# A change to a kernel

A Trainium2 kernel in Tile. Each change is traced through the code before it is run; then its result is given, and at the end why.

## The inputs

From the reference program:

~~~python
D_MODEL = 1024
BATCH = 1
SEQ = 512
DEPTH = 1
CHUNK = 64
QBLK = 128
N_MIXERS = 4
N_MEM = 256
ATT_HEADS = 16
ATT_HD = D_MODEL // ATT_HEADS
ML_HEADS = 4
ML_DK = D_MODEL // 2 // ML_HEADS
ML_DV = D_MODEL // ML_HEADS
GLA_HEADS = 4
GLA_DK = D_MODEL // 2 // GLA_HEADS
GLA_DV = D_MODEL // GLA_HEADS
GLA_RANK = 16
GLA_TAU = 16.0
XA_HEADS = 4
XA_HD = D_MODEL // XA_HEADS
D_FF = 2816
CONV_W = 3
DN_ALPHA = (2.0 * DEPTH) ** 0.25
DN_BETA = (8.0 * DEPTH) ** -0.25
LN_EPS = 1e-5
RMS_EPS = 1e-6
FOX_F_BIAS = 2.0
ML_F_BIAS = 3.0
SB_IN = 3 * D_MODEL
FOX_IN = 3 * D_MODEL + ATT_HEADS
ML_WIDTHS = [ML_HEADS * ML_DK, ML_HEADS * ML_DK, ML_HEADS * ML_DV, ML_HEADS * ML_DV, ML_HEADS, ML_HEADS]
GLA_WIDTHS = [GLA_HEADS * GLA_DK, GLA_HEADS * GLA_DK, GLA_HEADS * GLA_DV, GLA_HEADS * GLA_DV, GLA_RANK]
F32 = jnp.float32
HEAD_A = 64
N_HEADS_A = 8
C_A = N_HEADS_A * HEAD_A
R_DECAY = 64
R_ICLR = 64
R_VRES = 32
GN_EPS = HEAD_A * 1e-5
C_B = 512
C_C = 512
N_POOL_GROUPS = 4
def setup_inputs(seed=0):
    out = dict(first_inputs(seed))
    for name, value in second_inputs(seed + 1).items():
        if name != "x":
            out[name + "_2"] = value
    return out
def setup_inputs(seed=0):
    import zlib
    import numpy as np
    out = dict(_drawn_inputs(seed))
    spreads = {}
    factors = {'ffn_conv_b': 4.148,
     'rwkv_w_up_2': 28.766,
     'rwkv_a0_2': 4.333,
     'rwkv_k_k_2': 13.595,
     'rwkv_gn_b_2': 7.606,
     'rwkv_k_a_2': 2.693}
    for name, (base, spread) in spreads.items():
        noise = np.random.default_rng([zlib.crc32(name.encode()), seed]).standard_normal(out[name].shape)
        drawn = base * np.exp(spread * noise) if base else spread * noise
        out[name] = __import__('jax').numpy.asarray(drawn.astype(out[name].dtype))
    for name, factor in factors.items():
        out[name] = (out[name] * factor).astype(out[name].dtype)
    return out
~~~

## The kernel

This version passes the check below. Parts that the changes do not touch are left out, as marked.

~~~python
import math
import functools
from contextlib import ExitStack
import concourse.bass as bass
import concourse.tile as tile
from concourse import mybir
from concourse._compat import with_exitstack
from concourse.masks import make_identity
F32 = mybir.dt.float32
F32R = mybir.dt.float32r
I32 = mybir.dt.int32
AF = mybir.ActivationFunctionType
ALU = mybir.AluOpType
PSUM = bass.MemoryType.PSUM
P = 128
S = 512
D = 1024
KC = D // P
NT = S // P
M = 256
HD = 64
CH = 64
NCH = S // CH
NPAIR = 8
FF = 2816
NF = FF // P
ALPHA = 2.0 ** 0.25
LN_EPS = 1e-5
RMS_EPS = 1e-6
MAGIC = 0x5F3759DF
COLS = {}
_at = 0
for _n, _w in (("ffw0", 2 * NF), ("ffw1", 2 * NF), ("ffw2", 2 * NF), ("ffb", 2 * NF), ("mu", 17), ("w0", 4), ("a0", 4),
               ("k_k", 4), ("k_a", 4), ("r_k", 4), ("gn_w", 4), ("gn_b", 4), ("cw0", 4), ("cw1", 4), ("cw2", 4),
               ("pool_scale", 4), ("inv", 16)):
    COLS[_n] = _at
    _at += _w
C0 = float(math.exp(-0.5))
GN_EPS = 64e-5
def f32(ap):
    return ap.bitcast(F32)
class Split:
    def __init__(self, hi, lo):
        self.hi, self.lo = hi, lo
WAIT = {
    "quant": 1550, "turn1": 9, "turn2": 6, "sn0": 1, "sn1": 4, "sn2": 3, "sn3": 3, "st0": 5, "st1": 4, "st2": 5, "st3": 4,
    "gate": 4, "p1": 2, "p2": 5, "p3": 4, "p4": 3, "ac": 2, "tk": 2, "inv": 1, "invn": 2, "pw0": 4, "pw1": 4,
    "pw2": 6, "pw3": 7, "mx": 4, "ysp": 1, "gl": 1, "xc": 10, "x1": 1, "x2": 2, "x3": 2, "so": 2, "mp": 2, "pp": 1,
    "ss": 2, "us": 3, "ye": 4, "yo": 3, "yt": 1, "at0": 1, "at1": 1, "at2": 1, "at3": 1, "at4": 1,
    "at5": 2, "mh0": 2, "mh1": 3, "mh2": 1, "mh3": 2, "mh4": 1, "mix": 2, "as7": 2, "qa": 1650, "as": 1,
}
@with_exitstack
def model_kernel(ctx: ExitStack, tc: tile.TileContext, a: dict, out: bass.AP, dbg: dict):
    nc = tc.nc
    stop = dbg.get("stop")
    V, G, A, T = nc.vector, nc.gpsimd, nc.scalar, nc.tensor
    ctx.enter_context(tc.manual_schedule())
    const = ctx.enter_context(tc.tile_pool(name="const", bufs=1))
    wp = ctx.enter_context(tc.tile_pool(name="wp", bufs=1))
    big = ctx.enter_context(tc.tile_pool(name="big", bufs=1))
    sm = ctx.enter_context(tc.tile_pool(name="sm", bufs=1))
    psp = ctx.enter_context(tc.tile_pool(name="psp", bufs=1, space=PSUM))
    ALLS = slice(None)
    tok = lambda t: slice(t * P, (t + 1) * P)
    rows = lambda c: slice(32 * c, 32 * c + 32)
    hrow = lambda e: slice(HD * e, HD * e + HD)
    c3 = lambda x: x.rearrange("p (c t) -> p c t", t=CH)
    def bank(tag, name, shape=None):
        return psp.tile(shape or [P, S], F32, tag=tag, bufs={"g": 3, "a": 2, "b": 2, "c": 1}[tag], name=name)
    def bigt(name, shape, dt=F32R):
        return big.tile(shape, dt, tag="B", bufs=5, name=name)
    def big_split(name, shape):
        return Split(bigt(name + "h", shape), bigt(name + "l", shape))
    def sub(s, *idx):
        return Split(s.hi[idx], s.lo[idx])
    units = []
    spare_units = set()
    loaded, conved, taken, ringed, freed = [0], [0], [0], [0], [0]
    raws, ready, spare = {}, {}, []
    RAW, CONV = 2, 4
    raw_of = [lambda: wp.tile([P, 1024], F32, tag="wr", bufs=RAW, name="wr")]
    ahead, lo_ring = [3], [V]
    def w_load():
        i = loaded[0]
        if i >= len(units) or i >= conved[0] + RAW * len(raw_of):
            return False
        raws[i] = raw_of[i % len(raw_of)]()
        u = units[i]
        nc.sync.dma_start(raws[i] if len(u.shape) == 2 else raws[i].rearrange("p (k m) -> p k m", m=M), u)
        loaded[0] += 1
        return True
    def w_conv():
        i = conved[0]
        if i >= loaded[0]:
            return False
        if i in spare_units:
            if not spare:
                return False
            w = spare.pop(0)
            lo_of = V
        elif ringed[0] >= freed[0] + CONV:
            return False
        else:
            w = Split(wp.tile([P, 1024], F32R, tag="wh", bufs=CONV, name="wh"),
                      wp.tile([P, 1024], F32R, tag="wl", bufs=CONV, name="wl"))
            ringed[0] += 1
            lo_of = lo_ring[0]
        raw = raws.pop(i)
        A.copy(w.hi, raw)
        lo_of.tensor_tensor(w.lo, raw, f32(w.hi), ALU.subtract)
        ready[i] = w
        conved[0] += 1
        return True
    def w_take():
        i = taken[0]
        taken[0] += 1
        while i not in ready:
            w_load()
            if not w_conv():
                assert i in ready, "no room for the weights"
        return ready.pop(i)
    def w_done(n=1):
        freed[0] += n
    def pump():
        w_load()
        if conved[0] < taken[0] + ahead[0]:
            w_conv()
        w_load()
    def view(w, k, n):
        return Split(w.hi.rearrange("p (k n) -> p k n", k=k, n=n), w.lo.rearrange("p (k n) -> p k n", k=k, n=n))
    back = []
    clock = [0]
    wait = dict(WAIT, **dbg.get("wait", {}))
    quant = [wait["qa"]]
    def tick():
        for b in list(back):
            if b[1] > 0:
                b[1] -= 1
                continue
            try:
                b[1] = (next(b[0]) or 1) - 1
            except StopIteration:
                back.remove(b)
        pump()
    def drain():
        while back:
            tick()
    def until(done):
        while not done():
            tick()
    def beside(gen, wait=0):
        back.append([gen, wait])
    def together(*gens):
        left = [[g, 0] for g in gens]
        while left:
            for b in list(left):
                if b[1] > 0:
                    b[1] -= 1
                    continue
                try:
                    b[1] = (next(b[0]) or 1) - 1
                except StopIteration:
                    left.remove(b)
            if left:
                yield
    def mm(ps, l, r, start, stop):
        T.matmul(ps, l, r, start=start, stop=stop)
        clock[0] += max(r.shape[-1], 256) / 2.4
        if clock[0] >= quant[0]:
            clock[0] = 0
            return True
        return False
    def mm3(ps, pairs, start=True, stop=True, ticks=True):
        n = len(pairs)
        for z in range(3):
            for j, (l, r) in enumerate(pairs):
                due = mm(ps, (l.hi, l.hi, l.lo)[z], (r.hi, r.lo, r.hi)[z], start=start and z == 0 and j == 0,
                         stop=stop and z == 2 and j == n - 1)
                if due and ticks:
                    tick()
    def split_from(ps, hi, lo):
        A.copy(hi, ps)
        V.tensor_tensor(lo, ps, f32(hi), ALU.subtract)
    def split_to(x, hi, lo, eng=G):
        A.copy(hi, x)
        eng.tensor_tensor(lo, x, f32(hi), ALU.subtract)
        return Split(hi, lo)
    def gemm_T(ps, w, x, t0=0, t1=S):
        wv = view(w, KC, P)
        mm3(ps, [(sub(wv, ALLS, k), sub(x, ALLS, k, slice(t0, t1))) for k in range(KC)])
    def chunk(x, n=S, tag="g"):
        ps = bank(tag, "ps_chunk")
        gemm_T(ps[:, 0:n], w_take(), x, 0, n)
        w_done()
        return ps
    def chunks_by_halves(tags, x):
        pss = [bank(t, "ps_lead") for t in tags]
        ws = [w_take() for _ in tags]
        for ps, w in zip(pss, ws):
            gemm_T(ps[:, 0:256], w, x, 0, 256)
        def rest(ps, w):
            until(lambda: len(turned) == NT)
            gemm_T(ps[:, 256:S], w, x, 256, S)
            w_done()
            return ps
        return [functools.partial(rest, ps, w) for ps, w in zip(pss, ws)]
    def rsqrt(v, eps, fill=()):
        fill = list(fill)
        n = v.shape[1]
        new = lambda name: sm.tile([P, n], F32, tag=f"rs{n}", bufs=12, name=name)
        ve, nv, y, t = new("rs_v"), new("rs_n"), new("rs_y"), new("rs_t")
        V.tensor_scalar(ve, v, eps, None, ALU.add)
        V.tensor_scalar(nv, v, eps, -0.5, ALU.add, ALU.mult)
        V.tensor_scalar(y.bitcast(I32), ve.bitcast(I32), -0.5, float(MAGIC), ALU.mult, ALU.add)
        for _ in range(3):
            if n == 1:
                V.scalar_tensor_tensor(t, y, nv, y, ALU.mult, ALU.mult)
            else:
                V.tensor_tensor(t, y, y, ALU.mult)
                V.tensor_tensor(t, t, nv, ALU.mult)
            if fill:
                fill.pop(0)()
            V.scalar_tensor_tensor(y, t, 1.5, y, ALU.add, ALU.mult)
            if fill:
                fill.pop(0)()
        while fill:
            fill.pop(0)()
        return y
    def col(name, j=0, n=1):
        o = COLS[name] + j
        return colp[:, o:o + n]
    def row_param(make, src, name):
        t = make(name, [P, D])
        nc.sync.dma_start(t, src.partition_broadcast(P))
        return t
    parts = [(0, 14), (14, 22)]
    KEEP_AT = NF - 2
    POOLS = (3, 2, 1, 0)
    def rows_units(name, *steps):
        for n, cs in steps:
            for c in cs:
                if n:
                    spare_units.add(len(units))
                units.append(a[name][n, c])
    MEM_AT = 6
    for hp in range(NPAIR):
        if hp == MEM_AT:
            for u in range(2):
                spare_units.add(len(units))
                units.append(a["memT"][4 * u:4 * u + 4].rearrange("k p m -> p k m"))
        qk = [a["w_qk"][hp], a["w_qk"][NPAIR + hp]]
        v = lambda g: [a["w_v"][g, 0], a["w_v"][g, 1]]
        units += qk + v(0) if hp == 0 else qk + v((hp + 1) // 2) if hp % 2 and hp < 7 else qk
    units += [a["w_xk"][c] for c in range(8)]
    rows_units("w_o", (0, range(4)), (1, range(4)))
    units += [a["w_xv"][n, c] for n in range(2) for c in range(4)]
    units += [a["w_xq"][c] for c in range(8)]
    rows_units("w_xo", (0, range(3)), (1, range(3)), (0, [3]), (1, [3]))
    for f0, f1 in parts:
        for c in range(f0, f1):
            if c == KEEP_AT:
                rows_units("w_dn", (1, range(f0 // 2, f1 // 2)))
            units += [a["w_ff"][j] for j in (c, NF + c)]
        if f1 == NF:
            rows_units("w_dn", (0, range(f0 // 2, f1 // 2)))
        else:
            units += [a["w_dn"][n, c] for n in range(2) for c in range(f0 // 2, f1 // 2)]
    units += [a["w_in"][16]]
    units += [a["w_in"][4 * n + p] for p in (0, 1) for n in range(3)]
    units += [a["w_in"][c + i] for i in range(4) for c in (21, 25, 17, 29)]
    merge_units = lambda n: [u for d in range(0, 8, 2)
                             for u in (a["w_in"][41 + 8 * n + d], a["w_br"][n, d // 2], a["w_in"][42 + 8 * n + d])]
    units += merge_units(1)
    units += [a["w_in"][4 * n + p] for p in (2, 3) for n in range(3)]
    units += [a["w_in"][c + i] for i in POOLS for c in (33, 37)]
    units += [a["w_in"][12 + p] for p in (0, 1)]
    units += merge_units(2)
    units += [a["w_in"][12 + p] for p in (2, 3)]
    units += [a["w_in"][41 + d] for d in range(KC)] + [a["w_br"][0, d] for d in range(4)]
    rows_units("w_out", (1, range(4)), (0, range(4)))
    xT = big_split("xT", [P, KC, S])
    yT = big_split("yT", [P, NPAIR, S])
    x_raw = {}
    at_ctx = ExitStack()
    at = at_ctx.enter_context(tc.tile_pool(name="at", bufs=1))
    def att(tag, bufs, name, shape=None, dt=F32):
        return at.tile(shape or [P, S], dt, tag=tag, bufs=bufs, name=name)
    def load_x(k):
        x_raw[k] = att("w", 5, "xr")
        nc.sync.dma_start(x_raw[k], a["xT"][k])
    def conv_x(k):
        xr = x_raw.pop(k)
        A.copy(xT.hi[:, k], xr)
        V.tensor_tensor(xT.lo[:, k], xr, f32(xT.hi[:, k]), ALU.subtract)
    om = const.tile([P, 17], F32, name="om")
    oka = const.tile([P, 4], F32, name="oka")
    bd1 = const.tile([P, 2, HD], F32, name="bd1")
    bd1r = const.tile([P, 2, HD], F32R, name="bd1r")
    wup = const.tile([P, 512], F32, name="wup")
    def small_constants():
        V.tensor_scalar(om, col("mu", 0, 17), -1.0, 1.0, ALU.mult, ALU.add)
        V.tensor_scalar(oka, col("k_a", 0, 4), -1.0, 1.0, ALU.mult, ALU.add)
        nc.sync.dma_start(wup[0:64], a["w_up"])
        nc.sync.dma_start(wup[64:128], a["a_up"])
        G.memset(bd1, 0.0)
        for e in range(2):
            G.memset(bd1[hrow(e), e], 1.0)
        G.tensor_copy(bd1r, bd1)
    raw2 = [wp.tile([P, 1024], F32, tag="wr", bufs=RAW, name="wr") for _ in range(2)]
    first = [Split(wp.tile([P, 1024], F32R, tag="wh", bufs=CONV, name="wh"),
                   wp.tile([P, 1024], F32R, tag="wl", bufs=CONV, name="wl")) for _ in range(2)]
    def first_load(c, o):
        nc.sync.dma_start(raw2[c][:, o], units[c][:, o])
    def first_conv(c, o):
        A.copy(first[c].hi[:, o], raw2[c][:, o])
        V.tensor_tensor(first[c].lo[:, o], raw2[c][:, o], f32(first[c].hi[:, o]), ALU.subtract)
    FIRST = [(0, slice(0, 256)), 0, (1, slice(0, 256)), 1, (0, slice(256, 1024)), 2, (1, slice(256, 1024)), 3, 4, 5, 6, 7]
    order = [f for f in FIRST if f not in (5, 6, 7)]
    for f in order:
        load_x(f) if isinstance(f, int) else first_load(*f)
    for f in FIRST:
        if isinstance(f, int):
            conv_x(f)
            if f + 5 < KC:
                load_x(f + 5)
        else:
            first_conv(*f)
    for n in (loaded, conved, ringed):
        n[0] = 2
    ready.update(enumerate(first))
    colp = const.tile([P, a["cols"].shape[1]], F32, name="colp")
    nc.sync.dma_start(colp, a["cols"])
    ident = const.tile([P, P], F32, name="ident")
    make_identity(nc, ident)
    masks = at.tile([P, 3, S], F32, name="masks")
    G.memset(masks, 0.0)
    for m, o in [(0, 0), (0, 384), (1, 384), (2, 128), (2, 384)]:
        G.affine_select(out=masks[:, m, o:o + P], in_=masks[:, m, o:o + P], pattern=[[-1, P]],
                        compare_op=ALU.is_gt, fill=1.0, base=0, channel_multiplier=1)
    def qk_tile(name):
        return att("qk", 7, name, dt=F32R)
    k_lo = [at.tile([P, S], F32R, name=f"kl{e}") for e in range(2)]
    for e in range(2):
        A.mul(k_lo[e][hrow(1 - e)], masks[hrow(1 - e), 0], 0.0)
    def gemm_q(ps=None):
        if ps is None:
            ps = chunk(xT)
        q = [qk_tile("q") for _ in range(2)]
        for e in range(2):
            A.copy(q[e][hrow(e)], ps[hrow(e)])
        for e in range(2):
            own = hrow(e)
            V.tensor_tensor(q[e][hrow(1 - e)], ps[own], f32(q[e][own]), ALU.subtract)
        return q
    def gemm_k(ps=None):
        if ps is None:
            ps = chunk(xT)
        k = [Split(qk_tile("kh"), lo) for lo in k_lo]
        for o in range(2):
            for e in range(2):
                A.copy(k[e].hi[hrow((e + o) % 2)], ps[hrow(e)])
        for e in range(2):
            own = hrow(e)
            V.tensor_tensor(k[e].lo[own], ps[own], f32(k[e].hi[own]), ALU.subtract)
        return k
    vws = []
    def gemm_v(vs, t):
        if not vws:
            vws.extend(view(w_take(), 4, 256) for _ in range(2))
        ps = bank("g", "ps_v", [P, 2, 2, HD])
        mm3(ps.rearrange("p a b d -> p (a b d)"),
            [(sub(xT, ALLS, k, tok(t)), sub(vws[k // 4], ALLS, k % 4)) for k in range(KC)])
        if t == NT - 1:
            vws.clear()
            w_done(2)
        v = att("v", 8, "v", [P, 2, 4, HD], F32R)
        A.copy(v[:, :, 0::3, :], ps)
        V.tensor_tensor(v[:, :, 1:3, :], ps, f32(v[:, :, 0::3, :]), ALU.subtract)
        vs.append(v)
    def attention(hp, q, k, vs):
        w, wT = {}, {}
        def scores(ps, e, i, o):
            n = (i + 1) * P
            for z, part in enumerate((k[e].hi, k[e].lo)):
                T.matmul(ps[:, o:o + n], q[e][:, tok(i)], part[:, 0:n], start=z == 0, stop=z == 1)
        def weights_of(pss, m):
            keep = att("keep", 2, "keep")
            n = S // len(pss)
            for j, ps in enumerate(pss):
                A.activation(keep[:, j * n:(j + 1) * n], ps[:, 0:n], AF.Sigmoid, scale=-0.125)
            r = att("r", 2, "r")
            V.tensor_tensor_scan(r[:, ::-1], keep[:, ::-1], masks[:, m, ::-1], 1.0, ALU.mult, ALU.max)
            t = att("w", 5, "w")
            G.tensor_tensor(t[:, 0:S - 1], r[:, 1:S], r[:, 0:S - 1], ALU.subtract)
            zero = {0: t[:, 127:512:384], 1: t[:, 511:512], 2: t[:, 255:512:256]}[m]
            G.memset(zero, 0.0)
            return t
        def group(parts):
            ps = bank("b", "ps_t", [P, 4, P])
            s = Split(att("wth", 5, "wth", dt=F32R), att("wtl", 5, "wtl", dt=F32R))
            for n, (e, i, j) in enumerate(parts):
                src, o = w[e, i]
                T.transpose(ps[:, n], src[:, o + j * P:o + (j + 1) * P], ident)
                wT.setdefault((e, j), (s, n))
            split_from(ps.rearrange("p a b -> p (a b)"), s.hi, s.lo)
        pss = [bank("a", "ps_s") for _ in range(2)]
# ... lines 407 to 422 left out
        def values(e):
            ps = bank("ca"[e], "ps_o")
            for j in range(4):
                s, n = wT[e, j]
                wid = (4 - j) * P
                lhs = vs[j][:, hp % 2, 2 * e:2 * e + 2, :].rearrange("p a d -> p (a d)")
                for z, part in enumerate((s.hi, s.lo)):
                    T.matmul(ps[:, j * P:S], lhs, part[:, n * P:n * P + wid],
                             start=(j == 0 and z == 0), stop=(j == 3 and z == 1))
            own, oth = hrow(e), hrow(1 - e)
            A.copy(tmp[own], ps[oth])
            V.tensor_tensor(y[own], ps[own], tmp[own], ALU.add)
# ... lines 435 to 446 left out
        split_to(y, yT.hi[:, hp], yT.lo[:, hp])
    memT = bigt("memT", [P, 2, KC, M])
    memT = Split(memT[:, 0], memT[:, 1])
    for u in range(2):
        spare.append(Split(*[x[:, 4 * u:4 * u + 4].rearrange("p k m -> p (k m)") for x in (memT.hi, memT.lo)]))
    vs = {0: [], 1: [], 2: [], 3: []}
    for hp in range(NPAIR):
# ... lines 454 to 462 left out
        else:
            pss = [bank("g", "ps_chunk") for _ in range(2)]
            ws = [view(w_take(), KC, P) for _ in range(2)]
            for c in range(KC):
                for ps, w in zip(pss, ws):
                    mm3(ps, [(sub(w, ALLS, c), sub(xT, ALLS, c))], start=c == 0, stop=c == KC - 1)
            w_done(2)
            q, k = gemm_q(pss[0]), gemm_k(pss[1])
        if hp == 0:
# ... lines 472 to 479 left out
    small_constants()
    quant[0] = wait["quant"]
    kT = bigt("kT", [P, 2, KC, M])
    kT = Split(kT[:, 0], kT[:, 1])
    hres = bigt("hres", [P, NT, D], F32)
    for t in range(NT):
        nc.sync.dma_start(hres[:, t], a["x"][t])
    for c in range(KC):
        ps = chunk(memT, M)
        split_from(ps[:, 0:M], kT.hi[:, c], kT.lo[:, c])
    drain()
    def dump(tiles):
        for k, t in enumerate(tiles):
            nc.sync.dma_start(out[k], t)
    if stop == "y1":
# ... lines 495 to 502 left out
    def half(t, n):
        return hres[:, t, n * 512:(n + 1) * 512]
    def row_stats(t, n):
        if n == 0:
            stats[t] = sm.tile([P, 2, 6], F32, tag="bn", bufs=4, name="bn")
        V.bn_stats(stats[t][:, n], half(t, n))
    def add_residual(ps, t, n, scale=ALPHA):
        if scale is None:
            V.tensor_tensor(half(t, n), half(t, n), ps, ALU.add)
        else:
            V.scalar_tensor_tensor(half(t, n), half(t, n), scale, ps, ALU.mult, ALU.add)
    def moments(t):
        mv = sm.tile([P, 2], F32, tag="mv", bufs=4, name="mv")
        V.bn_aggr(mv, stats[t])
        return mv
    def layer_norm(pool, t, g, b):
        mv = moments(t)
        tmp = pool.tile([P, D], F32, tag="lnt", bufs=1, name="lnt")
        def centred(o):
            o = slice(o, o + 256)
            V.scalar_tensor_tensor(tmp[:, o], hres[:, t, o], mv[:, 0:1], g[:, o], ALU.subtract, ALU.mult)
        rs = rsqrt(mv[:, 1:2], LN_EPS, [functools.partial(centred, o) for o in range(0, D, 256)])
        for n in range(2):
            cs = slice(512 * n, 512 * n + 512)
            V.scalar_tensor_tensor(half(t, n), tmp[:, cs], rs, b[:, cs], ALU.mult, ALU.add)
    def to_T(src, hT, t, c, diag=None):
        ps = bank("b", "ps_hT", [P, 4, P])
        for k in range(4):
            s = src[:, (4 * c + k) * P:(4 * c + k + 1) * P]
            if diag is None:
                T.transpose(ps[:, k], s, ident)
            else:
                T.matmul(ps[:, k], s, diag, start=True, stop=True)
        d = (ALLS, slice(4 * c, 4 * c + 4), tok(t))
        split_from(ps, hT.hi[d], hT.lo[d])
    PLAN = [((0, 1), 0, 0, 8), ((0,), 1, 0, 8), ((1,), 1, 0, 8)] + [((t,), n, 0, 8) for t in (2, 3) for n in range(2)]
    PLAN2 = [((0, 1), 0, 0, 8), ((2,), 0, 0, 8)] + [((t,), 1, 0, 8) for t in range(3)] + [((3,), n, 0, 8) for n in range(2)]
    def gemm_rows(x, finish, room, plan=PLAN, kept=()):
        ws = {}
        if room:
            spare.extend(room)
            ahead[0] = 4
        else:
            ws.update(kept)
        pss = {}
        for step in plan:
            if callable(step):
                step()
                continue
            ts, n, k0, k1 = step
            for k in range(k0, k1):
                if (n, k // 2) not in ws:
                    ws[n, k // 2] = view(w_take(), 2, 512)
                for t in ts:
                    if k == 0:
                        pss[t, n] = bank("g", "ps_rows")
                    mm3(pss[t, n], [(sub(x(k), ALLS, tok(t)), sub(ws[n, k // 2], ALLS, k % 2))], start=k == 0, stop=k == 7)
                if k % 2 and n == 0 and ts[-1] == 3:
                    w_done()
            if k1 == 8:
                for t in ts:
                    finish(t, n, pss.pop((t, n)))
        ahead[0] = 3
    def run_ahead(room):
        spare.extend(room)
        ahead[0] = 8
    def kept_units():
        return {(1, k): view(w_take(), 2, 512) for k in range(4)}
    def spare_in(h, l):
        h, l = (x.rearrange("p a b -> p (a b)").rearrange("p (u n) -> p u n", n=1024) for x in (h, l))
        return [Split(h[:, i], l[:, i]) for i in range(4)]
    turned = set()
    def turn(src, hT, t, diag=None):
        for c in range(2):
            to_T(src, hT(), t, c, diag)
            if c == 0:
                yield
        turned.add(t)
    xa_ctx = ExitStack()
    xa = xa_ctx.enter_context(tc.tile_pool(name="xa", bufs=1))
    def four(name, shape, dt=F32):
        return xa.tile(shape, dt, tag="four", bufs=2, name=name)
    gb1, gb = [], []
    xa_big = lambda name: xa.tile([P, KC, S], F32R, tag="hT", bufs=2, name=name)
    hT = Split(xa_big("h1Th"), xa_big("h1Tl"))
    def finish_norm(pool, gb, hT, turn_wait):
        def finish(t, n, ps):
            add_residual(ps, t, n)
            row_stats(t, n)
            if n == 1:
                layer_norm(pool, t, *gb)
                beside(turn(hres[:, t], hT, t), wait[turn_wait])
        return finish
    def eight(name, shape):
        return xa.tile(shape, F32R, tag="eight", bufs=2, name=name)
    gemm_rows(lambda k: sub(yT, ALLS, k), finish_norm(xa, gb1, lambda: hT, "turn1"),
              spare_in(eight("wxh", [P, 8, 512]), eight("wxl", [P, 8, 512])),
              PLAN2[:2] + [lambda: gb1.extend(row_param(four, a[n][0], n) for n in ("ln_g", "ln_b"))] + PLAN2[2:])
    vm = eight("vm", [P, 2, 2, D])
    vm = Split(vm[:, 0], vm[:, 1])
    for n in range(2):
        pss = [bank(t, "ps_v2") for t in ("gg", "gc")[n]]
        for k in range(KC):
# ... lines 606 to 609 left out
            if k % 2:
                w_done()
        for m in range(2):
            d = (ALLS, m, slice(n * 512, (n + 1) * 512))
# ... lines 614 to 620 left out
    def memory_head(h):
        pT = Split(four("pTh", [P, 2, S], F32R), four("pTl", [P, 2, S], F32R))
        prs = []
        for t0 in (0, 2):
# ... lines 625 to 628 left out
            mx, nm, sums, ri = (sm.tile([P, 2], F32, tag=n, bufs=4, name=n) for n in ("mx", "nm", "sums", "ri"))
            V.reduce_max(mx, ps, mybir.AxisListType.X)
            V.tensor_scalar(nm, mx, -1.0 / 16, None, ALU.mult)
            e = xa.tile([P, 2, M], F32, tag="e", bufs=2, name="e")
# ... lines 633 to 635 left out
            for u in range(2):
                V.tensor_scalar(e[:, u], e[:, u], ri[:, u:u + 1], None, ALU.mult)
            prs.append(e)
            yield wait[f"mh{t0 // 2}"]
        for t0, pr in zip((0, 2), prs):
            ps = bank("b", "ps_pT", [P, 2, 2, P])
            for u in range(2):
# ... lines 643 to 647 left out
        for c in range(2):
# ... lines 649 to 652 left out
            attended.add(2 * h + c)
    for i, t in enumerate((bigt("oT0", [P, 4, 2, S]), eight("oT1", [P, 4, 2, S]))):
        for c in range(4):
            oT[4 * i + c] = Split(t[:, c, 0], t[:, c, 1])
    def in_turn(gens, n):
        for i in range(n):
            while len(gens) == i:
                yield
            yield from gens[i]
            yield wait["mh4"]
    heads = []
    until(lambda: len(turned) == NT)
    turned.clear()
    for c in range(KC):
        ps = chunk(hT)
        split_from(ps, qT.hi[:, c], qT.lo[:, c])
        if c % 2:
            heads.append(memory_head(c // 2))
            if c == 1:
                beside(in_turn(heads, 4))
    def after_heads():
        drain()
        gb.extend(row_param(four, a[n][1], n) for n in ("ln_g", "ln_b"))
    room = spare_in(xa_big("wxh"), xa_big("wxl"))
    h2 = {}
    def h2T():
        if not h2:
            h2["t"] = big_split("h2T", [P, KC, S])
        return h2["t"]
    def oT_of(k):
        until(lambda: k in attended)
        return oT[k]
    gemm_rows(oT_of, finish_norm(xa, gb, h2T, "turn2"), room,
              [((0, 1), 0, 0, 6), ((0,), 1, 0, 6), after_heads, ((0, 1), 0, 6, 8), ((0,), 1, 6, 8)] + PLAN[2:])
    hT = h2T()
    if stop == "h2":
        dump([hres[:, t] for t in range(NT)])
        xa_ctx.close()
        return
    xa_ctx.close()
    ff_ctx = ExitStack()
    ff = ff_ctx.enter_context(tc.tile_pool(name="ff", bufs=1))
    ff_row = lambda n, s: ff.tile(s, F32, name=n)
    ln_g, ln_b = (row_param(ff_row, a[n][2], n) for n in ("ln_g", "ln_b"))
    pre = row_param(ff_row, a["pre_w"][0], "pre")
    dram = ctx.enter_context(tc.tile_pool(name="dram", bufs=1, space=bass.MemoryType.DRAM))
    x2 = dram.tile([NT, P, D], F32, name="x2")
    h3 = {}
    def h3T():
        if not h3:
            h3["t"] = big_split("h3T", [P, KC, S])
        return h3["t"]
    gv = {}
    gv_big = {}
    def conv(j, ps):
        cw = lambda r: col(f"ffw{r}", j)
        c = ff.tile([P, S], F32, tag="c", bufs=6, name="c")
        A.activation(c, ps, AF.Identity, scale=cw(2), bias=col("ffb", j))
        for r in (1, 0):
            V.scalar_tensor_tensor(c[:, 2 - r:S], ps[:, 0:S - 2 + r], cw(r), c[:, 2 - r:S], ALU.mult, ALU.add)
        return c
    def gated(f, cg, cv):
        end = f == NF - 1
        A.activation(cg, cg, AF.Gelu_apprx_tanh)
        (V if end else G).tensor_tensor(cv, cg, cv, ALU.mult)
        yield wait["gl" if end else "gate"]
        if f < 8:
            if f % 4 == 0:
                gv_big[f // 4] = bigt("gvb", [P, 4, 2, S])
            g = gv_big[f // 4][:, f % 4]
        else:
            g = ff.tile([P, 2, S], F32R, tag="gv", bufs=8, name="gv")
        gv[f] = split_to(cv, g[:, 0], g[:, 1], V if end else G)
    until(lambda: {0, 1} <= turned)
    lead = chunks_by_halves("ggga", hT)
    for pi, (f0, f1) in enumerate(parts):
        if pi:
            run_ahead(spare_in(bigt("wxh", [P, 8, 512]), bigt("wxl", [P, 8, 512])))
        for f in range(f0, f1):
            if f == KEEP_AT:
                kept = kept_units()
            cs = []
            for isv in range(2):
                ps = lead.pop(0)() if lead else chunk(hT)
                cs.append(conv(f + NF * isv, ps))
            beside(gated(f, *cs))
        last = pi == 1
        def gated_of(f):
            until(lambda: f in gv)
            return gv[f]
        def finish_down(t, n, ps):
            add_residual(ps, t, n, None if last else ALPHA)
            if last:
                row_stats(t, n)
                if n == 1:
                    layer_norm(ff, t, ln_g, ln_b)
                    if stop != "x2":
                        beside(second_in(t, *second_norm(t)), wait[f"sn{t}"])
        def second_norm(t):
            nc.sync.dma_start(x2[t], hres[:, t])
            ms = sm.tile([P, 2], F32, tag="ms2", bufs=4, name="ms")
            hp = ff.tile([P, D], F32, tag="hp", bufs=2, name="hp")
            for n in range(2):
                cs = slice(512 * n, 512 * n + 512)
                sq = ff.tile([P, 512], F32, tag="sq", bufs=2, name="sq")
                A.activation(sq, half(t, n), AF.Square, accum_out=ms[:, n:n + 1])
                G.tensor_tensor(hp[:, cs], half(t, n), pre[:, cs], ALU.mult)
            return ms, hp
        def second_in(t, ms, hp):
            ms2 = sm.tile([P, 1], F32, tag="ms", bufs=4, name="ms2")
            V.tensor_scalar(ms2, ms[:, 0:1], ms[:, 1:2], 1.0 / D, ALU.add, ALU.mult)
            nx = rsqrt(ms2, RMS_EPS)
            diag = None
            if t < NT - 1:
                A.mul(hp, hp, nx)
            else:
                diag = ff.tile([P, P], F32, tag="diag", bufs=1, name="diag")
                V.tensor_scalar(diag, ident, nx, None, ALU.mult)
            yield wait[f"st{t}"]
            yield from turn(hp, h3T, t, diag)
        if last:
            turned.clear()
            gemm_rows(lambda k: gated_of(f0 + k), finish_down, (), kept=kept)
        else:
            for n in range(2):
                pss = [bank(t, "ps_d") for t in ("aabb" if n == 0 else "gggc")]
                for f in range(f0, f1):
                    if (f - f0) % 2 == 0:
                        w = view(w_take(), 2, 512)
                    for t in range(NT):
                        mm3(pss[t], [(sub(gated_of(f), ALLS, tok(t)), sub(w, ALLS, (f - f0) % 2))], start=f == f0, stop=f == f1 - 1)
                    if (f - f0) % 2:
                        w_done()
                for t in range(NT):
                    finish_down(t, n, pss[t])
    if stop == "x2":
        dump([hres[:, t] for t in range(NT)])
        ff_ctx.close()
        return
    until(lambda: {0, 1} <= turned)
    hT = h3T()
    lead = chunks_by_halves("ggga", hT)
    until(lambda: len(turned) == NT)
    drain()
    ff_ctx.close()
    b2 = ctx.enter_context(tc.tile_pool(name="b2", bufs=1))
    def slot(name, shape=None, dt=F32):
        return b2.tile(shape or [P, S], dt, tag="p", bufs=20, name=name)
    def temp(name, shape=None, dt=F32):
        return b2.tile(shape or [P, S], dt, tag="e", bufs=6, name=name)
    def double(name):
        return b2.tile([P, NT, 4, CH], F32, tag="d", bufs=2, name=name)
    def quad(name, shape, dt=F32):
        return b2.tile(shape, dt, tag="q4", bufs=3, name=name)
    reset = b2.tile([P, NCH, CH], F32, name="reset")
    G.memset(reset, 1.0)
    G.memset(reset[:, :, 0:1], 0.0)
    tri = b2.tile([P, 2, CH], F32, name="tri")
    id64 = b2.tile([P, CH], F32, name="id64")
    G.memset(tri, 1.0)
    for e in range(2):
        for z in range(2):
            v = tri[hrow(e), z]
            G.affine_select(out=v, in_=v, pattern=[[1, CH]], compare_op=ALU.is_gt if z == 0 else ALU.is_ge,
                            fill=0.0, base=0, channel_multiplier=-1)
        G.tensor_copy(id64[hrow(e)], ident[hrow(e), hrow(e)])
    def proj_in():
        return lead.pop(0)() if lead else chunk(hT)
    def shifted(j, name, make):
        ps = proj_in()
        s = make(name)
        A.activation(s, ps, AF.Identity, scale=om[:, j:j + 1])
        V.scalar_tensor_tensor(s[:, 1:S], ps[:, 0:S - 1], col("mu", j), s[:, 1:S], ALU.mult, ALU.add)
        return s
    def silu(x, name, ps=False, make=temp):
        sg = make(name + "_s")
        A.activation(sg, x, AF.Sigmoid)
        (V if ps else G).tensor_tensor(sg, x, sg, ALU.mult)
        return sg
    NB2 = 2
    misc = bigt("misc", [P, 16, 2, P], F32)
    ar = misc[:, 0:8].rearrange("p (q z h) e d -> p q z (h e d)", q=2, z=2)
    vu = misc[:, 8:16]
    wa = b2.tile([P, S], F32, name="wa")
    pc = b2.tile([P, NB2, NCH, 1], F32, name="pc")
    rkv, bvs, keep = {}, {}, {}
    ycur, zss, ysplit, normed = {}, {}, set(), set()
    kr = lambda h: slice(CH * h, CH * h + CH)
    ur = lambda h: slice(CH * (1 - h), CH * (1 - h) + CH)
    sts = ar[:, :, 0].rearrange("p q (g d) -> p q g d", d=CH)
    def rwkv_pair(p, ab, abd, a21):
        r, k, v = rkv.pop(p)
        q = p % NB2
        sg, ai = slot("sg"), slot("ai")
        for z, (o, b) in enumerate(((sg, "w0"), (ai, "a0"))):
            ps = bank("b", "ps_wa")
            T.matmul(ps, wup[hrow(z), tok(p)], wa[hrow(z)], start=True, stop=True)
            A.activation(o, ps, AF.Sigmoid, bias=col(b, p))
        sq = slot("sq")
        A.activation(sq, k, AF.Square, scale=col("k_k", p))
        cs = slot("cs")
        V.tensor_tensor_scan(cs, reset.rearrange("p c t -> p (c t)"), sg, 0.0, ALU.mult, ALU.add)
        yield wait["p1"]
        ps = bank("b", "ps_ss")
        for t in range(NT):
            T.matmul(ps[:, 2 * t:2 * t + 2], sq[:, tok(t)], bd1[:, :, 0], start=True, stop=True)
        ss = sm.tile([P, 8], F32, tag="ss", bufs=2, name="ss")
        V.tensor_scalar(ss, ps[:, 0:8], 1e-24, None, ALU.max)
        ri = rsqrt(ss, 0.0)
        rb = slot("rb", [P, 8, HD])
        A.copy(rb, ri.unsqueeze(2).to_broadcast([P, 8, HD]))
        km = slot("km")
        A.activation(km, ai, AF.Identity, scale=col("k_a", p), bias=oka[:, p:p + 1])
        G.tensor_tensor(km, k, km, ALU.mult)
        dec = b2.tile([P, NCH, CH + 1], F32, tag="dec", bufs=1, name="dec")
# ... lines 868 to 872 left out
        ps = bank("b", "ps_ri")
# ... lines 874 to 884 left out
        ps = bank("b", "ps_rk")
# ... lines 886 to 901 left out
        def tokens(src):
            ps = bank("b", "ps_tok", [P, 4, P])
            for t in range(NT):
                T.transpose(ps[:, t], src[:, tok(t)], ident)
            return ps
        ps = tokens(v)
# ... lines 908 to 933 left out
        for h in range(2):
            ps = tokens(kbh.rearrange("p t z i -> p (t z i)")[:, 512 * h:512 * h + 512])
            kbt.append(slot("kbt", [P, 4, P]))
            A.copy(kbt[h], ps)
            yield wait["tk"]
        ps = bank("c", "ps_av", [P, NT, 2, CH])
# ... lines 940 to 947 left out
    def rwkv_steps(b):
        pairs = (2 * b, 2 * b + 1)
        ab = quad("ab", [64, 32, 32])
        abd = dram.tile([NB2, 2, NT, 2, 2, 32, 32], F32, name=f"abd{b}")
        xtd = dram.tile([NB2, 2, NT, 4, 32, 32], F32, name=f"xtd{b}")
        a21 = slot("a21", [P, NB2, 8, 32])
        def prepared(p):
            while p not in rkv:
                yield
            if p % 2:
                yield wait["pp"]
            yield from rwkv_pair(p, ab, abd, a21)
# ... lines 960 to 965 left out
        for j in range(31):
            n = 31 - j
            tm = b2.tile([64, 256], F32, tag="tm", bufs=1, name="tm")[:, 0:(j + 1) * n].rearrange("p (c i) -> p c i", i=n)
# ... lines 969 to 984 left out
        def blocks(l, r, of, to):
            ps = bank("b", "ps_x", [P, 16, 32])
            for n in range(16):
                for h in range(2):
                    T.matmul(ps[rows(2 * h + to), n], l[rows(2 * h + of), n], r[rows(2 * h + of), n], start=True, stop=True)
            return ps
        ps = blocks(a21.rearrange("p q n i -> p (q n) i"), xn, 0, 1)
# ... lines 992 to 994 left out
        ps = blocks(t1, xc[:, :, 32:64], 1, 0)
# ... lines 996 to 999 left out
        def chunk_solve(p):
            at_, av = keep[p][:2]
            q = p % NB2
            pss = [bank("a", "ps_w", [P, NT, 2, CH]) for _ in range(2)]
            for z, x in enumerate((at_, av)):
                for t in range(NT):
                    for e in range(2):
# ... lines 1007 to 1032 left out
        def chunk_adds(p):
            kbt = keep[p][2]
            q = p % NB2
            ps = bank("c", "ps_n", [P, NCH, CH])
            for g in range(NCH - 1):
                for e in range(2):
                    T.matmul(ps[hrow(e), g], kbt[g // 4][:, g % 4, hrow(e)], vu[:, g, q, hrow(e)],
                             start=g == 0, stop=g == NCH - 2)
            A.copy(sts[:, q, 0:NCH - 1], ps[:, 0:NCH - 1])
# ... lines 1042 to 1048 left out
        for g in range(1, NCH - 1):
            ps = bank("c", "ps_st", [P, NB2, CH])
            for q, p in enumerate(pairs):
                for e in range(2):
                    T.matmul(ps[hrow(e), q], mt[p][hrow(e), g], sts[hrow(e), q, g - 1], start=q == 0, stop=q == 1)
# ... lines 1054 to 1062 left out
        for g in range(NCH):
            t, h = divmod(g, 2)
            for q, p in enumerate(pairs):
                for e in range(2):
                    T.matmul(ys[e][kr(h), q, t], keep[p][3][e][:, g], vu[:, g, q, hrow(e)],
                             start=False, stop=g >= NCH - 2 and q == 1)
        yt = vu.rearrange("p g q d -> p (g q d)")[:, 0:1024].rearrange("p (q t e d) -> p q t e d", q=2, t=NT, e=2)
        mv = sm.tile([P, 2, 2, NT, 2], F32, tag="gmv", bufs=2, name="gmv")
        for e in range(2):
            for q in range(2):
                for t in range(NT):
                    bs = sm.tile([P, 6], F32, tag="gbs", bufs=4, name="gbs")
# ... lines 1075 to 1079 left out
        va = sm.tile([P, 2, 2, NT], F32, tag="gva", bufs=2, name="gva")
# ... lines 1081 to 1085 left out
        yield wait["ye"]
        for q, p in enumerate(pairs):
            ps = bank("b", "ps_yT")
            for t in range(NT):
# ... lines 1090 to 1095 left out
    def new_y(name):
        ysplit.clear()
        ycur["t"] = bigt(name, [P, 2, 4, S])
    def y_split(i, x):
        yield wait["ysp"]
        split_to(x, ycur["t"][:, 0, i], ycur["t"][:, 1, i])
        ysplit.add(i)
    def rwkv_out(p):
        while p not in zss:
            yield
        o = temp("yo")
        V.scalar_tensor_tensor(o, bvs[p], col("gn_b", p), zss.pop(p), ALU.add, ALU.mult)
        yield wait["yo"]
        ya[p] = split_to(o, slot("yah", dt=F32R), slot("yal", dt=F32R))
    def short_conv(i):
        ps = proj_in()
        cu = temp("cu")
        A.copy(cu, ps)
        ps = proj_in()
# ... lines 1115 to 1119 left out
        ps = proj_in()
# ... lines 1121 to 1124 left out
    def pool(i, pw):
        x = temp("pu")
        A.copy(x, proj_in())
        pooled = {}
        beside(pool_window(i, x, pooled))
        zs = silu(proj_in(), "pz", ps=True)
        beside(pool_mix(i, pw, pooled, zs), wait["mix"])
# ... lines 1132 to 1145 left out
    def pool_mix(i, pw, pooled, zs):
        while not pooled:
            yield
        yield wait["mx"]
        ps = bank("b", "ps_mix")
        mm3(ps, [(sub(pw, ALLS, i), pooled["h"])], ticks=False)
        V.scalar_tensor_tensor(zs, ps, col("pool_scale", i), zs, ALU.mult, ALU.mult)
        yield from y_split(i, zs)
    def gate(g):
        A.activation(g, proj_in(), AF.Sigmoid)
        return g
    def merge(n):
        if "t" not in mT:
            mT["t"] = bigt("merged", [P, KC, S], F32)
        merged = mT["t"]
        y = [sub(Split(ycur["t"][:, 0], ycur["t"][:, 1]), ALLS, i) for i in range(4)] if n else ya
        for d in range(KC):
            g = gate(temp("gate")) if n else gates[:, d]
            if d % 2 == 0:
                w = w_take()
            wv = Split(*[x.rearrange("p (c k n) -> p c k n", c=2, k=4) for x in (w.hi, w.lo)])
            if n:
                until(lambda: len(ysplit) == 4)
            ps = bank("g", "ps_br")
            mm3(ps, [(sub(wv, ALLS, d % 2, k), y[k]) for k in range(4)])
            if d % 2:
                w_done()
            if n == 1:
                V.tensor_tensor(merged[:, d], ps, g, ALU.mult)
# ... lines 1175 to 1184 left out
    ps = proj_in()
    A.activation(wa, ps, AF.Identity, scale=om[:, 16:17])
    V.scalar_tensor_tensor(wa[:, 1:S], ps[:, 0:S - 1], col("mu", 16), wa[:, 1:S], ALU.mult, ALU.add)
    A.activation(wa[0:64], wa[0:64], AF.Tanh)
    def rwkv_all():
        for b in range(2):
            yield from rwkv_steps(b)
    def rwkv_in(b):
        for p in (2 * b, 2 * b + 1):
            rkv[p] = tuple(shifted(4 * n + p, "rkv"[n], slot) for n in range(3))
# ... lines 1195 to 1208 left out
    for p in range(4):
# ... lines 1210 to 1213 left out
        if p < 2:
            until(lambda: p in normed)
            beside(rwkv_out(p), 2)
    gates = bigt("gates", [P, KC, S], F32)
    for d in range(KC):
        gate(gates[:, d])
# ... lines 1220 to 1227 left out
    def fin(d):
        m = mT["t"][:, d]
        mg[d] = Split(mgh[:, d], slot("mgl", dt=F32R))
        A.copy(mg[d].hi, m)
        V.tensor_tensor(mg[d].lo, m, f32(mg[d].hi), ALU.subtract)
    post = quad("post", [P, D])
    nc.sync.dma_start(post, a["post_w"][0].partition_broadcast(P))
    run_ahead(spare_in(bigt("wxh", [P, 8, 512]), bigt("wxl", [P, 8, 512])))
    raw_of.append(lambda: quad("wr", [P, 1024]))
    mgh = bigt("mgh", [P, KC, S])
    merge(0)
    xr, oh = {}, {}
    def load_xr():
        for t in range(NT):
            xr[t] = [slot("xr") for _ in range(2)]
            for z in range(2):
                nc.sync.dma_start(xr[t][z], x2[t][:, 512 * z:512 * z + 512])
    def finish_out(t, n, ps):
        cs = slice(512 * n, 512 * n + 512)
        if n == 0:
            stats[t] = sm.tile([P, 2, 6], F32, tag="bn", bufs=4, name="bn")
        V.bn_stats(stats[t][:, n], ps)
        if n == 1:
            mv = moments(t)
            ms = sm.tile([P, 1], F32, tag="ms", bufs=4, name="ms")
            V.scalar_tensor_tensor(ms, mv[:, 0:1], mv[:, 0:1], mv[:, 1:2], ALU.mult, ALU.add)
        o = oh[t, n] = temp("oh")
        def scaled(z):
            z = slice(z, z + 512 // (1 + n))
            V.tensor_tensor(o[:, z], ps[:, z], post[:, cs][:, z], ALU.mult)
        if n == 0:
            scaled(0)
            return
        rs = rsqrt(ms, RMS_EPS, [functools.partial(scaled, z) for z in (0, 256)])
        for z in (1, 0):
            cs = slice(512 * z, 512 * z + 512)
# ... lines 1264 to 1267 left out
def pack(inputs):
# ... lines 1269 to 1271 left out
    def cols(w):
        k, n = w.shape
        return w.reshape(k // P, P, n // P, P).transpose(2, 1, 0, 3).reshape(n // P, P, k)
    def rows(w, n, kc):
        k, m = w.shape
        return w.reshape(k // (P * kc), kc, P, m // n, n).transpose(3, 0, 2, 1, 4).reshape(m // n, k // (P * kc), P, kc * n)
    def tok(x):
        return x.T.reshape(x.shape[1] // P, P, x.shape[0])
# ... lines 1280 to 1299 left out
    r["cols"] = np.concatenate([v.reshape(-1, P).T for v in vecs] + [inv], axis=1)
    r["w_in"] = cols(s("w_in"))
    wb = s("w_branch")
    r["w_br"] = np.stack([cols(wb[n]).reshape(4, 2, P, 512).transpose(0, 2, 1, 3).reshape(4, P, 1024) for n in range(3)])
# ... lines 1304 to 1311 left out
def build(nc, arrays, out_shape, dbg):
    args = {n: nc.dram_tensor(f"in_{n}_dram", v.shape, mybir.dt.from_np(v.dtype), kind="ExternalInput").ap()
            for n, v in arrays.items()}
    out = nc.dram_tensor("out_0_dram", out_shape, F32, kind="ExternalOutput").ap()
    with tile.TileContext(nc) as tc:
        model_kernel(tc, args, out, dbg)
def kernel(**inputs):
    import concourse.bacc as _bacc
    from concourse.bass_utils import run_bass_kernel_spmd as _run
    nc = _bacc.Bacc("TRN2", target_bir_lowering=False, num_devices=1)
    arrays = pack(inputs)
    build(nc, arrays, (1, S, D), {})
    r = _run(nc, [{f"in_{n}_dram": v for n, v in arrays.items()}], core_ids=[0])
    return r.results[0]["out_0_dram"]
~~~

## The check

Each version is built for the chip and then run in the instruction-level simulator with its race detector on. The run must end, and the outputs must be finite and agree with the reference within bounds. A version can fail by a data race, a semaphore race, a deadlock, NaN or inf, wrong values, a read of memory that it has not written, or a refusal by the build. The simulator fills memory that was never written with NaN and refuses most reads of bytes that still belong to an earlier tile. Tile gives a tile its slot at its first write; tiles of one tag take their slots in the order in which the code first writes them, while other ready work may be reordered; a deadlock over slots is found when the kernel is built. The race detector takes semaphore waits and drains, with what follows from them, as order. Queue order serves between TensorE's matmuls and transposes, except in the row-tile case below; on another engine it does not order a compute instruction's write after an earlier compute instruction's read, whatever the distance. It also counts as data races, when nothing orders them, two engines on one PSUM bank and 32-partition quadrant, reads included; two matmuls from different row tiles of one tiling mode into one bank and quadrant; and two Pool instructions in which different Q7 cores both read or both write the same 16 partitions, the cores being counted from each operand's start partition. A wait on an engine's compute instruction covers its earlier compute instructions. Most reads of SBUF or PSUM bytes last written under another tensor's name are refused, padding included.

## Change 1, to the kernel above

~~~diff
--- before.py
+++ after.py
@@ -43,7 +43,7 @@
     def __init__(self, hi, lo):
         self.hi, self.lo = hi, lo
 WAIT = {
-    "quant": 1550, "turn1": 9, "turn2": 6, "sn0": 1, "sn1": 4, "sn2": 3, "sn3": 3, "st0": 5, "st1": 4, "st2": 5, "st3": 4,
+    "quant": 1550, "turn1": 6, "turn2": 6, "sn0": 1, "sn1": 4, "sn2": 3, "sn3": 3, "st0": 5, "st1": 4, "st2": 5, "st3": 4,
     "gate": 4, "p1": 2, "p2": 5, "p3": 4, "p4": 3, "ac": 2, "tk": 2, "inv": 1, "invn": 2, "pw0": 4, "pw1": 4,
     "pw2": 6, "pw3": 7, "mx": 4, "ysp": 1, "gl": 1, "xc": 10, "x1": 1, "x2": 2, "x3": 2, "so": 2, "mp": 2, "pp": 1,
     "ss": 2, "us": 3, "ye": 4, "yo": 3, "yt": 1, "at0": 1, "at1": 1, "at2": 1, "at3": 1, "at4": 1,
@@ -193,17 +193,18 @@
         gemm_T(ps[:, 0:n], w_take(), x, 0, n)
         w_done()
         return ps
-    def chunks_by_halves(tags, x):
+    def chunks_by_halves(tags, x, spares=0):
         pss = [bank(t, "ps_lead") for t in tags]
         ws = [w_take() for _ in tags]
         for ps, w in zip(pss, ws):
             gemm_T(ps[:, 0:256], w, x, 0, 256)
-        def rest(ps, w):
+        def rest(ps, w, ring):
             until(lambda: len(turned) == NT)
             gemm_T(ps[:, 256:S], w, x, 256, S)
-            w_done()
+            if ring:
+                w_done()
             return ps
-        return [functools.partial(rest, ps, w) for ps, w in zip(pss, ws)]
+        return [functools.partial(rest, ps, w, i >= spares) for i, (ps, w) in enumerate(zip(pss, ws))]
     def rsqrt(v, eps, fill=()):
         fill = list(fill)
         n = v.shape[1]
@@ -265,8 +266,9 @@
             rows_units("w_dn", (0, range(f0 // 2, f1 // 2)))
         else:
             units += [a["w_dn"][n, c] for n in range(2) for c in range(f0 // 2, f1 // 2)]
-    units += [a["w_in"][16]]
-    units += [a["w_in"][4 * n + p] for p in (0, 1) for n in range(3)]
+    rows_of_in = [a["w_in"][16]] + [a["w_in"][4 * n + p] for p in (0, 1) for n in range(3)]
+    spare_units.update(range(len(units), len(units) + 2))
+    units += rows_of_in
     units += [a["w_in"][c + i] for i in range(4) for c in (21, 25, 17, 29)]
     merge_units = lambda n: [u for d in range(0, 8, 2)
                              for u in (a["w_in"][41 + 8 * n + d], a["w_br"][n, d // 2], a["w_in"][42 + 8 * n + d])]
@@ -772,6 +774,8 @@
             yield from turn(hp, h3T, t, diag)
         if last:
             turned.clear()
+            lead_w = bigt("wl2", [P, 2, 2, 1024])
+            spare.extend(Split(lead_w[:, u, 0], lead_w[:, u, 1]) for u in range(2))
             gemm_rows(lambda k: gated_of(f0 + k), finish_down, (), kept=kept)
         else:
             for n in range(2):
@@ -791,7 +795,7 @@
         return
     until(lambda: {0, 1} <= turned)
     hT = h3T()
-    lead = chunks_by_halves("ggga", hT)
+    lead = chunks_by_halves("gggaac", hT, 2)
     until(lambda: len(turned) == NT)
     drain()
     ff_ctx.close()
~~~

### Trace

1. The diff, hunk by hunk.
 - `WAIT["turn1"]` goes from 9 to 6: the ticks before `turn` writes `h1Th`/`h1Tl` (xa tag `hT`).
 - `chunks_by_halves` gains `spares=0`; `rest` calls `w_done()` only for index `i >= spares`.
 - `units`: same contents and order, but the `w_in[16]` unit and the next one are put into `spare_units`.
 - Last FFN part: a new `bigt("wl2", [P, 2, 2, 1024])`, pool `big`, tag `B`, `bufs=5`, is cut into two `Split`s in `spare`.
 - The second-layer lead: tags `"gggaac"` with `spares=2`, so six PSUM banks and six weights.

2. `turn1`. `finish_norm` issues `layer_norm` before `beside(turn(...))`, so the writes to `hres[:, t]` precede the transposes in the code at either count. `h1Th` and `h1Tl` are the two tiles of xa tag `hT` (bufs 2), and `room = spare_in(xa_big("wxh"), ...)` is built only after the eight `chunk(hT)` calls. `ident` is old. The TensorE transpose may stall on V three ticks sooner, which is only timing. This closes.

3. `spares` in the first FFN lead: `chunks_by_halves("ggga", hT)` leaves 0, so `i >= 0` always holds and four `w_done()` follow as before. Closes.

4. Ring accounting for the second lead. `w_conv` for an index in `spare_units` pops from `spare` and does not raise `ringed`. Lead units 0 and 1 come from `wl2`; units 2 to 5 from the ring with `CONV = 4`. The six `w_take()` come before any `w_done`, so four ring entries must be open: ringed may reach freed + 4. Part 1's `w_dn` n=0 units are freed in `gemm_rows` at `k % 2 and n == 0 and ts[-1] == 3`, four times, before the lead. So 4 of 4 fit. `rest` frees indices 2 to 5, four in total. Balanced.

5. Is `spare` in the right order? Before the new lines it held four from `wxh`/`wxl`. `KEEP_AT` = 20: `rows_units("w_dn", (1, range(7, 11)))` makes four spare units, all taken by `kept_units()`. So `spare` is empty when `wl2`'s two are added, and they go to the next two spare indices, `w_in[16]` and `w_in[0]`. Shapes: each piece is [P,1024], F32R, like the ring's. `view(w, KC, P)` needs 8*128 = 1024. Legal for ScalarE and VectorE writes and for matmul reads. Both halves are fully written by `A.copy(w.hi, raw)` and the subtract before any read.

6. PSUM. `"gggaac"` uses three `g`, two `a`, one `c`, within 3, 2, 1. In part 1 only `g` and `b` banks are used by `gemm_rows` and `turn`, so the six are free when the lead starts. The `c` lead is the sixth (k of pair 1), popped in `rwkv_in(0)`. Could pair 0 want `c` for `ps_av` first? After pair 0's three leads, two more `rest` calls remain, each 24 matmuls of 256 columns, 24 * 106.7 = 2560, under two ticks of 1550 each. `rwkv_pair` counts p1 = 2, p2 = 5 and more before `ps_av`; the start line is left out, so this is not fully closed, but it looks late enough.

7. Tag `B` slots. Bytes: `xT` is [8,512]*4 = 16 KiB per partition; `wl2` is 2*2*1024*4 = 16 KiB. The slot size does not grow, so there is no space refusal. The count of live tiles is the question.
 - Part 0: `hres`, `h2Th`, `h2Tl`, `gvb` (f 0..3), `gvb` (f 4..7): 5 of 5.
 - Part 1 start: `run_ahead(spare_in(bigt("wxh", ...), bigt("wxl", ...)))` replaces the two `gvb` after part 0's down projection: `hres`, `h2Th`, `h2Tl`, `wxh`, `wxl`: 5 of 5. Values f 14..21 go to `ff` tag `gv`, not `B`.
 - After f = 21: `h2Th` and `h2Tl` have their last reads. Three live, two slots free. In the old code these two are exactly what `h3Th` and `h3Tl` take.

8. When is `wl2` first written? `ahead[0]` is 8 from `run_ahead`; `gemm_rows` with `room=()` leaves it at 8 until its end. Four ring units (`w_dn` n=0) precede it. In the first step `((0, 1), 0, 0, 8)` taken grows, and `pump` converts the next unit whenever `conved < taken + 8`. The spare units need no ring space, so `wl2` is filled within the first few ticks, 3*2*8 = 48 matmuls of 213 ns, about six ticks. So `wl2` takes one of the two free slots. It is then read by the lead matmuls after `gemm_rows`, the second halves later still, so it stays live throughout.

9. When are `h3Th` and `h3Tl` first written? `finish_down(0, 1)` runs after step `((0,), 1, 0, 8)` and does `beside(second_in(0, ...), wait["sn0"])` with sn0 = 1, then `yield wait["st0"]` = 5, then `turn(hp, h3T, 0)`. Each later step of PLAN is 24 matmuls of 213, 5120 ns, about three ticks. Seven or eight ticks fall in the steps of t = 2. There `to_T` calls `split_from(ps, hT.hi[d], hT.lo[d])`: ScalarE writes `h3Th`, VectorE writes `h3Tl`.

10. Slots at that point: `hres`, `wxh`, `wxl`, `wl2`, `h3Th` = 5. `h3Tl` is the sixth. Can any of the five be released first?
 - `wxh`/`wxl` hold `kept`, the n=1 weights, `ws.update(kept)`; PLAN reads them up to `((3,), 1, 0, 8)`, the last step.
 - `hres` is read and written by `add_residual` and `second_norm(3)` after that step.
 - `wl2` waits for the lead, which follows `gemm_rows` and reads `h3T` itself as its moving operand.
 - `h3Th` is read by the lead and later chunks.
 None is released before code that stands after the blocked write.

11. Could reordering escape it? `ctx.enter_context(tc.manual_schedule())` keeps the order of the code, so VectorE's `h3Tl` write stands ahead of its later `add_residual` for t = 2 and 3. Those free the `g` banks (three) that the t = 3 matmuls need, and those matmuls are the last readers of `wxh`/`wxl`. The ring closes: the write of `h3Tl` waits for a slot; the slot waits for the t = 3, n = 1 matmul; that matmul waits for a bank freed by VectorE work behind the write. Were `h3T` first to get both slots, `wl2` would lack one instead, but step 8's order puts `wl2` first.

12. Weighing. The hunks on `turn1`, ring counts, shapes and banks close or look sound. The `B` demand is six live tiles for five slots, independent of timing, found while slots are assigned at build. No data can be wrong before that. The forecast is a deadlock over the slots of tag `B`.

Verdict before the run: it deadlocks (chance of passing: 4 in 100).

### Result

The version deadlocked.

~~~text
DeadlockException: Deadlock detected!
Tile h3Tl_6627 (needed by I-6634, InstTensorTensor from kernel.py::183) is waiting for a slot of tag 'B' of pool 'big' (bufs=5); all of that tag's slots are held by h3Th_6626, hres_2126, wl2_6386, wxh_5773, wxl_5774.
If the tiles on a line above must be live at the same time, raise bufs= for their tag or give some of them another tag.
  line 1327, in kernel: build(nc, arrays, (1, S, D), {})
  line 1320, in build: with tile.TileContext(nc) as tc:
~~~

## Trying a fix

Step 10 found this: the message's waiting h3Tl_6627 is `split_from`'s VectorE write (I-6634), and h3Th_6626, hres_2126, wl2_6386, wxh_5773 and wxl_5774 hold all five `B` slots. `wl2` must be first written only after the last matmul on `kept`.

~~~diff
--- before.py
+++ after.py
@@ -775,7 +775,7 @@
         if last:
             turned.clear()
+            gemm_rows(lambda k: gated_of(f0 + k), finish_down, (), kept=kept)
             lead_w = bigt("wl2", [P, 2, 2, 1024])
             spare.extend(Split(lead_w[:, u, 0], lead_w[:, u, 1]) for u in range(2))
-            gemm_rows(lambda k: gated_of(f0 + k), finish_down, (), kept=kept)
         else:
             for n in range(2):
~~~

With `spare` empty, `w_conv` stops at `w_in[16]` until `gemm_rows` ends. Then `wxh` and `wxl` have had their last reads, so `hres`, `h3Th`, `h3Tl` and `wl2` need four of five slots. The six-bank lead stays, with four ring entries and two spares. Later tiles find `wl2` free after two `rest` calls. The remaining risk is pair 0 wanting bank `c` before lead 5 ends, in partly left-out code. Chance of passing: 86 in 100.

The patched version passed the check.

The build and the simulator run end without an error, and the patched version was not run on a chip. It cures the fault and keeps six lead banks and two spares, but gives up converting lead weights during `gemm_rows`. "`wl2` must be first written only after" the last matmul on `kept` is false as a sole cure: a place outside tag `B` would also avoid the sixth tile, if the memory has room for it, which no run shows. `turn1` was not tested alone.

## Why change 1 failed

Tile places each tile of a tag in one of its `bufs` slots at its first write, and the slot returns only when an earlier holder has had its last use; the rule comes from the check's text and the message. Before the change the two slots that `h2Th` and `h2Tl` leave went to `h3T`, and the lead units went through the ring, outside tag `B`.

On a chip. The build stops while the instructions are being ordered, so no program exists and nothing reaches a chip.

The trace in hindsight. The forecast was right, and by the real cause; steps 7 to 10 decide it. Step 11 is false in "that matmul waits for a bank freed by VectorE work behind the write": with 24 matmuls and three ticks a step, `h3Tl` is first written in step `((2,), 1, 0, 8)`, after the finish of (2,0), so (2,1), (3,0) and (3,1) fit the three `g` banks. What holds them is `turn` of t=1, whose transposes are queued before the (3,1) matmuls. They read `hp` after `A.mul(hp, hp, nx)`, and that `nx` comes from VectorE's `rsqrt`, which stands behind the blocked write. They also want a third `b` bank, while `turn` of t=0 holds both. Step 6 left the `c` bank open because of left-out lines; the patched version keeps that bank and passes, so in its order `c` causes no deadlock.

To carry over. When a prefetch buffer is added under a full tag, count the tiles live together from its first write to its last read, including the output tiles that its reader also needs, against `bufs`.
